# A change to a kernel

A Trainium2 kernel in Tile. Each change is traced through the code before it is run; then its result is given, and at the end why.

## The inputs

From the reference program:

~~~python
D_MODEL = 2048
BATCH = 1
SEQ = 256
DEPTH = 1
D_MIX = D_MODEL
RET_HEADS = 8
RET_DK = 128
RET_DV = 128
RET_QK_WIDTH = RET_HEADS * RET_DK
RET_WIDTH = RET_HEADS * RET_DV
RET_CHUNK = 128
SWA_HEADS = 16
SWA_KV_HEADS = 2
SWA_HEAD_DIM = 64
SWA_WIDTH = SWA_HEADS * SWA_HEAD_DIM
SWA_KV_WIDTH = SWA_KV_HEADS * SWA_HEAD_DIM
WINDOW = 128
MEM_LEN = 256
XA_HEADS = 4
XA_HEAD_DIM = D_MODEL // XA_HEADS
D_FF = 5632
ROPE_THETA = 10000.0
EPS = 1e-6
IN_SIZES = [RET_QK_WIDTH, RET_QK_WIDTH, RET_WIDTH, RET_WIDTH, SWA_WIDTH, SWA_KV_WIDTH, SWA_KV_WIDTH]
IN_COLS = sum(IN_SIZES)
IN_SPLITS = [int(v) for v in np.cumsum(IN_SIZES)[:-1]]
kernel_name = "hymba_retention_swa_macaron_block"
_drawn_inputs = setup_inputs
def setup_inputs(seed: int = 0) -> dict:
    key = jax.random.key(seed)
    ks = jax.random.split(key, 24)
    f32 = jnp.float32
    L, D = DEPTH, D_MODEL
    def w(k, shape, fan_in):
        return jax.random.normal(k, shape, f32) * (fan_in ** -0.5)
    def gain(k, shape):
        return 1.0 + 0.02 * jax.random.normal(k, shape, f32)
    return {
        "x": jax.random.normal(ks[0], (BATCH, SEQ, D), f32),
        "mem": jax.random.normal(ks[1], (BATCH, MEM_LEN, D), f32),
        "ffn1_norm": gain(ks[2], (L, D)),
        "ffn1_w_gate": w(ks[3], (L, D, D_FF), D),
        "ffn1_w_up": w(ks[4], (L, D, D_FF), D),
        "ffn1_w_down": w(ks[5], (L, D_FF, D), D_FF),
        "mix_norm": gain(ks[6], (L, D)),
        "w_in": w(ks[7], (L, D, IN_COLS), D),
        "ret_gn_gain": gain(ks[8], (L, RET_WIDTH)),
        "swa_sinks": 0.5 * jax.random.normal(ks[9], (L, SWA_HEADS), f32),
        "w_out": w(ks[10], (L, D_MIX, D), D_MIX),
        "xa_norm": gain(ks[11], (L, D)),
        "mem_norm": gain(ks[12], (L, D)),
        "xa_wq": w(ks[13], (L, D, D), D),
        "xa_wkv": w(ks[14], (L, D, 2 * D), D),
        "xa_wo": w(ks[15], (L, D, D), D),
        "ffn2_norm": gain(ks[16], (L, D)),
        "ffn2_w_gate": w(ks[17], (L, D, D_FF), D),
        "ffn2_w_up": w(ks[18], (L, D, D_FF), D),
        "ffn2_w_down": w(ks[19], (L, D_FF, D), D_FF),
        "final_norm": gain(ks[20], (D,)),
    }
def setup_inputs(seed=0):
    import zlib
    import numpy as np
    out = dict(_drawn_inputs(seed))
    spreads = {}
    factors = {'ffn1_norm': 5.414,
     'mix_norm': 3.41,
     'ret_gn_gain': 7.801,
     'swa_sinks': 62.656,
     'xa_norm': 8.0,
     'mem_norm': 8.0,
     'ffn2_norm': 7.964,
     'final_norm': 8.242}
    for name, (base, spread) in spreads.items():
        noise = np.random.default_rng([zlib.crc32(name.encode()), seed]).standard_normal(out[name].shape)
        drawn = base * np.exp(spread * noise) if base else spread * noise
        out[name] = __import__('jax').numpy.asarray(drawn.astype(out[name].dtype))
    for name, factor in factors.items():
        out[name] = (out[name] * factor).astype(out[name].dtype)
    return out
~~~

## The kernel

This version passes the check below. Parts that the changes do not touch are left out, as marked.

~~~python
import math
from contextlib import ExitStack
import numpy as np
import concourse.bass as bass
import concourse.tile as tile
from concourse import mybir
from concourse.masks import make_identity
from concourse._compat import with_exitstack
F32 = mybir.dt.float32
F32R = mybir.dt.float32r
AF = mybir.ActivationFunctionType
ALU = mybir.AluOpType
AX = mybir.AxisListType
P = 128
S = 256
D = 2048
DFF = 5632
KD = D // P
RH = 8
SH = 16
EPS = 1e-6
NEG = -3.0e38
C_COSR, C_SINR, C_COSS, C_SINS, C_MASK, C_END = 0, 256, 512, 640, 768, 1024
G_FFN1, G_MIX, G_XA, G_MEM, G_FFN2, G_GN = 0, 16, 32, 48, 64, 80
LOOKAHEAD = 3
AHEAD = 4
TAIL = 4
WARM = 9
FIRST = 16
TURN = 5
SWA_EVERY = 5
@with_exitstack
def decoder_block(ctx: ExitStack, tc: tile.TileContext, a: dict, out: bass.AP):
    nc = tc.nc
    const = ctx.enter_context(tc.tile_pool(name="const", bufs=1))
    wpool = ctx.enter_context(tc.tile_pool(name="wpool", bufs=4))
    work = ctx.enter_context(tc.tile_pool(name="work", bufs=1))
    small = ctx.enter_context(tc.tile_pool(name="small", bufs=8))
    dram = ctx.enter_context(tc.tile_pool(name="dram", bufs=4, space=bass.MemoryType.DRAM))
    ps_acc = ctx.enter_context(tc.tile_pool(name="ps_acc", bufs=2, space=bass.MemoryType.PSUM))
    ps_tmp = ctx.enter_context(tc.tile_pool(name="ps_tmp", bufs=4, space=bass.MemoryType.PSUM))
    uid = [0]
    def nm(s):
        uid[0] += 1
        return f"{s}_{uid[0]}"
    def blk(dt=F32R):
        return work.tile([P, 4, 2, S], dt, tag="blk", name=nm("blk"), bufs=13)
    def t2k(dt=F32):
        return work.tile([P, 512], dt, tag="t2k", name=nm("t2k"), bufs=10)
    def tmp_ps(dt=F32):
        return ps_tmp.tile([P, 512], dt, tag="tmp", name=nm("tmp"))
    def sm(n, tag="sm"):
        return small.tile([P, n], F32, tag=tag, name=nm(tag))
    def copy(dst, src, **kw):
        return nc.scalar.activation(dst, src, AF.Copy, **kw)
    def halves(hi, lo, src):
        copy(hi, src)
        nc.vector.tensor_tensor(lo, src, hi, ALU.subtract)
    hT = [const.tile([P, 4, S], F32, tag=f"h{b}", name=f"h{b}") for b in range(4)]
    gains = const.tile([P, 88], F32, tag="gains", name="gains")
    ident = const.tile([P, P], F32, tag="ident", name="ident")
    ctab = const.tile([P, C_END], F32, tag="ctab", name="ctab")
    sinks = const.tile([P, SH], F32, tag="sinks", name="sinks")
    mhalf = const.tile([P, 4], F32, tag="mhalf", name="mhalf")
    nc.scalar.dma_start(hT[0][:, :1, :], a["x"][:P, :1, :])
    nc.scalar.dma_start(gains, a["gains"])
    make_identity(nc, ident)
    nc.vector.memset(mhalf, -0.5)
    ones = const.tile([P, P], F32, tag="ones", name="ones")
    nc.vector.memset(ones, 1.0)
    warm = tmp_ps()
    for _ in range(WARM):
        nc.tensor.matmul(warm[:, :P], ident, ident, start=True, stop=True)
    st = {}
    units = []
    tasks = []
    clock = [0]
    def later(delay, fn):
        tasks.append((clock[0] + delay, len(tasks), fn))
    def when(ready, delay, fn):
        def attempt():
            if ready():
                fn()
            else:
                later(1, attempt)
        later(delay, attempt)
    def order(after, ins):
        tc.add_manual_dep(
            ins, after.name,
            mybir.DependencyInfo(mybir.DependencyClass.NoSync, mybir.DependencyReason.DATA),
            reason="program order",
        )
    anchored = (mybir.EngineType.PE, mybir.EngineType.Activation, mybir.EngineType.DVE)
    seen = [0, {}]
    def look():
        known = nc.cur_bb.bb.instructions
        for ins in known[seen[0] :]:
            seen[1][ins.engine] = ins
        seen[0] = len(known)
        return dict(seen[1])
    def run(x):
        tasks.remove(x)
        last = look()
        at = seen[0]
        x[2]()
        for ins in nc.cur_bb.bb.instructions[at:]:
            if ins.engine in anchored and ins.engine in last:
                order(last[ins.engine], ins)
    def run_due():
        while True:
            due = [x for x in tasks if x[0] <= clock[0]]
            if not due:
                return
            run(min(due, key=lambda x: (x[0], x[1])))
    def run_until(ready):
        while not ready():
            run(min(tasks, key=lambda x: (x[0], x[1])))
    class Unit:
        def __init__(self, w, index, n, lhs, done, blocks, per_half=False, pair=False):
            self.w, self.n, self.lhs, self.done = w[2 * index : 2 * index + 2] if pair else w[index], n, lhs, done
            self.blocks, self.per_half, self.pair = list(blocks), per_half, pair
            self.then = None
            units.append(self)
# ... lines 124 to 131 left out
    def together():
        units[-2].then = units[-1]
# ... lines 134 to 146 left out
    def load(w, piece, count):
        wf = wpool.tile([P, 2, 1024], F32, tag="wf", name=nm("wf"), bufs=3)
        nc.sync.dma_start(wf[:, :count, :], w[piece : piece + count].rearrange("c p n -> p c n"))
        return [wf[:, i, :] for i in range(count)]
    def load_pair(w, piece):
        wf = wpool.tile([P, 2, 1024], F32, tag="wf", name=nm("wf"), bufs=3)
        nc.sync.dma_start(wf, w[:, piece].rearrange("f p n -> p f n"))
        v = wf.rearrange("p f (k n) -> p k f n", n=S)
        return [v[:, 2 * i : 2 * i + 2] for i in range(2)]
    def split(wf, n, parts, after=None):
        wh, wl = (wpool.tile([P, 1024], F32R, tag=x, name=nm(x)) for x in ("wh", "wl"))
# ... lines 158 to 169 left out
    def pin(engines=None):
        prev = {}
        for ins in nc.cur_bb.bb.instructions:
            if engines is not None and ins.engine not in engines:
                continue
            if ins.engine in prev:
                order(prev[ins.engine], ins)
            prev[ins.engine] = ins
    def run_stream():
# ... lines 179 to 181 left out
        for i in range(0, FIRST, 4):
            if i == 0:
                both, dst = [], []
                for u, _, _, piece, _, _ in steps[:2]:
                    wf = wpool.tile([P, 2, 1024], F32, tag="wf", name=nm("wf"), bufs=3)
# ... lines 187 to 209 left out
        def prepare(upto):
            fetch(upto)
            while nxt[0] < min(upto, len(steps)):
# ... lines 213 to 217 left out
                nxt[0] += 1
        def by_tokens(u, acc, x, wh, wl, ks, t, first, last):
            ts = slice(t * P, (t + 1) * P)
            o = acc[:, t, : u.n]
            for i, k in enumerate(ks):
                three(
                    o, x[:, k, 0, ts], x[:, k, 1, ts], wh[:, i, :], wl[:, i, :],
                    first and i == 0, last and i == len(ks) - 1,
                )
        held = []
        for at, (u, b, ks, _, first, last) in enumerate(steps):
# ... lines 229 to 240 left out
            if first:
                u.acc = [ps_acc.tile([P, 2, 512], F32, tag="acc", name=nm("acc"))] * 2
                if u.per_half:
                    u.acc[1] = ps_acc.tile([P, 2, 512], F32, tag="acc", name=nm("acc"))
# ... lines 245 to 257 left out
            if last:
                if u.per_half:
                    u.done(u.acc[0], 0)
                    for y in held:
                        by_tokens(*y)
                    u.done(u.acc[1], 1)
                else:
                    u.done(u.acc[0])
        run_until(lambda: not tasks)
        pin([mybir.EngineType.SP])
    def split_turned(tp, gcol):
        x = blk()
        for b in range(2):
            v = tp[b].rearrange("p (k s) -> p k s", k=2)
            if gcol is None:
                ks = slice(2 * b, 2 * b + 2)
                halves(x[:, ks, 0, :], x[:, ks, 1, :], v)
            else:
                gained(x[:, 2 * b : 2 * b + 2], v, gcol + 2 * b)
        return x
    def gained(x, v, gcol):
        for k in range(v.shape[1]):
            g = gains[:, gcol + k : gcol + k + 1]
            copy(x[:, k, 0, :], v[:, k, :], scale=g)
            nc.vector.scalar_tensor_tensor(x[:, k, 1, :], v[:, k, :], g, x[:, k, 0, :], ALU.mult, ALU.subtract)
    class Norm:
        def __init__(self, gcol, name, delay, spread=False):
            self.gcol, self.delay, self.spreads = gcol, delay, spread
            self.blocks = {}
            self.rs = const.tile([P, 2], F32, tag=name, name=name)
            self.sums = self.rows = None
            self.left = 4
            self.ready = False
        def block(self, b, src):
            self.some(b, src, 0)
        def some(self, b, src, k):
            if b not in self.blocks:
                self.blocks[b] = blk()
            x = self.blocks[b]
            for v in src:
                gained(x[:, k : k + v.shape[1]], v, self.gcol + 4 * b + k)
                k += v.shape[1]
        def stat(self, src):
            for v in src:
                for k in range(0, v.shape[1], 2):
                    y = t2k()
                    nc.scalar.activation(y.rearrange("p (k s) -> p k s", k=2), v[:, k : k + 2, :], AF.Square)
                    if self.sums is None:
                        self.sums = y
                    else:
                        nc.vector.tensor_tensor(self.sums, self.sums, y, ALU.add)
            self.left -= 1
            if self.left == 0:
                later(self.delay, self.finish)
        def finish(self):
            x = self.sums
            nc.vector.tensor_tensor(x[:, :S], x[:, :S], x[:, S:], ALU.add)
            tp = tmp_ps()
            for t in range(2):
                nc.tensor.matmul(tp[:, t : t + 1], x[:, t * P : (t + 1) * P], ones[:, :1], start=True, stop=True)
            ms = sm(2, "ms")
            nc.vector.tensor_scalar(ms, tp[:, :2], 1.0 / D, EPS, ALU.mult, ALU.add)
            nc.gpsimd.tensor_tensor(self.rs, ms, mhalf[:, :2], ALU.pow)
            self.ready = True
            if self.spreads:
                later(3, self.spread)
        def spread(self):
            tp = tmp_ps()
            for t in range(2):
                rep = t2k()[:, :P]
                nc.vector.tensor_scalar(rep, ones, self.rs[:, t : t + 1], None, ALU.mult)
                nc.tensor.transpose(tp[:, t * P : (t + 1) * P], rep, ident)
            self.rows = work.tile([P, S], F32, tag="rows", name=nm("rows"), bufs=1)
            copy(self.rows, tp[:, :S])
        def scale(self, t):
            return self.rs[:, t : t + 1]
        def spread_over(self, x):
            run_until(lambda: self.rows is not None)
            r = self.rows.rearrange("p (o s) -> p o s", o=1).broadcast_to([P, 2, S])
            nc.vector.tensor_tensor(x, x, r, ALU.mult)
    def squares_of(x):
        return x if len(x.shape) == 4 else x.rearrange("p (q g j) -> p q g j", q=4, g=4)
    def cross(src, then, room=None, delay=TURN):
        room = [None, None] if room is None else room
        boxes = []
        out = []
        sq = [t2k() for _ in src]
        for x, v in zip(sq, src):
            nc.vector.transpose(x.rearrange("p (g q j) -> p q g j", g=4, q=4), squares_of(v))
        def write():
            for x in sq:
                boxes.append(dram.tile([P, 512], F32, tag="box", name=nm("box")))
                nc.sync.dma_start(boxes[-1], x)
        def read():
            for box, dst in zip(boxes, room):
                dst = t2k() if dst is None else dst
                far = box.rearrange("(i r) (g n) -> g r i n", i=4, g=4)
                for g in range(4):
                    nc.sync.dma_start(dst[32 * g : 32 * g + 32, :].rearrange("p (i n) -> p i n", i=4), far[g])
                out.append(dst.rearrange("p (i q j) -> p q i j", i=4, q=4))
        later(1, write)
        later(2, read)
        later(delay, lambda: then(out))
    def halves_of(out, x):
        for t in range(2):
            hi, lo = (x[:, :, c, t * P : (t + 1) * P].rearrange("p q (a j) -> p q a j", a=4) for c in range(2))
            halves(hi, lo, out[t])
        return x
    def three(o, ah, al, bh, bl, start, stop):
        nc.tensor.matmul(o, ah, bh, start=start, stop=False)
        nc.tensor.matmul(o, ah, bl, start=False, stop=False)
        nc.tensor.matmul(o, al, bh, start=False, stop=stop)
    def to_h(w, lhs, factor, blocks, norm=None, then=None):
        def done(acc, b):
            def add(out):
                for t in range(2):
                    v = hT[b][:, :, t * P : (t + 1) * P].rearrange("p q (a j) -> p q a j", a=4)
                    nc.vector.tensor_tensor(v, v, out[t], ALU.add)
                if norm is not None:
                    norm.block(b, [hT[b]])
                    norm.stat([hT[b]])
                if then is not None:
                    then(b)
            if factor == 1.0:
                cross([acc[:, t, :] for t in range(2)], add)
            else:
                s = [t2k() for _ in range(2)]
                for t in range(2):
                    copy(s[t], acc[:, t, :], scale=factor)
                cross(s, add, s)
        for b in range(4):
            Unit(w, b, 512, lhs, lambda acc, b=b: done(acc, b), blocks, pair=True)
    def ffn(norm, w_gate, w_up, down):
        gated = {}
        made = {}
        acts = {}
        def gate_done(b):
            def done(acc):
                assert norm.ready
                gated[b] = [t2k() for _ in range(2)]
                for t in range(2):
                    nc.scalar.activation(gated[b][t], acc[:, t, :], AF.Silu, scale=norm.scale(t))
            return done
        def up_done(b):
            def done(acc):
                s = gated.pop(b)
                for t in range(2):
                    nc.vector.scalar_tensor_tensor(s[t], acc[:, t, :], norm.scale(t), s[t], ALU.mult, ALU.mult)
                def made(out):
                    acts[b] = halves_of(out, blk())
                cross(s, made, s)
            return done
        for g, fbs in enumerate((range(0, 6), range(6, 11))):
            for b in fbs:
                Unit(w_gate, b, 512, norm.blocks, gate_done(b), range(4), pair=True)
                Unit(w_up, b, 512, norm.blocks, up_done(b), range(4), pair=True)
                if b == 0 and norm is not n1:
                    together()
            down(g, acts, fbs)
    n1 = Norm(G_FFN1, "n1", 2)
    for b in range(4):
# ... lines 419 to 422 left out
        later(4 * b + 2 * (b < 3), lambda b=b: n1.stat([hT[b]]))
    def load_x(b, lo, hi):
        nc.sync.dma_start(hT[b][:, lo:hi, :], a["x"][b * P : (b + 1) * P, lo:hi, :])
    def load_tables():
        nc.sync.dma_start(ctab, a["ctab"])
        nc.sync.dma_start(sinks, a["sinks"])
    later(24, load_tables)
    nmix = Norm(G_MIX, "nmix", 3, spread=True)
    def near_mix(b):
        if b == 0:
            st["dmat"] = blk(F32).rearrange("p k c s -> p (k c) s")
            nc.sync.dma_start(st["dmat"], a["dmat"].rearrange("p (n s) -> p n s", n=RH))
    def ffn1_down(g, acts, fbs):
        if g == 0:
            to_h(a["ffn1_w_down"], acts, 0.5, fbs)
        else:
            to_h(a["ffn1_w_down"], acts, 0.5, fbs, nmix, near_mix)
    ffn(n1, a["ffn1_w_gate"], a["ffn1_w_up"], ffn1_down)
    mixT = {}
    def rope(x, t, nh, dst):
        c, s1, s2 = (
            ctab[:, at + t * 64 : at + t * 64 + w].rearrange("p (o d) -> p o d", o=1).broadcast_to([P, nh, w])
# ... lines 445 to 451 left out
    def scaled(acc, t, n, norm):
        x = t2k()
        copy(x[:, :n], acc[:, t, :n], scale=norm.scale(t))
        return x
    def skv_done(acc):
        box = blk().rearrange("p k c s -> p (k c s)")
# ... lines 458 to 460 left out
        for t in range(2):
# ... lines 462 to 466 left out
            kd.append(r)
        def turned():
            tp = tmp_ps()
            for g in range(2):
                for t in range(2):
                    nc.tensor.transpose(
                        tp[:, g * S + t * P : g * S + (t + 1) * P], kd[t][:, g, :, :].rearrange("p c d -> p (c d)"),
                        ident,
                    )
            halves(st["k"][:, :, 0, :], st["k"][:, :, 1, :], tp.rearrange("p (g s) -> p g s", g=2))
        later(4, turned)
    def swa_group(g, t, heads, q, probs):
        nh = len(heads)
        nkey = (t + 1) * P
        per = S // nkey
        s = t2k()
        sv3 = s.rearrange("p (n k) -> p n k", n=nh)
        mask = ctab[:, C_MASK + S - nkey : C_MASK + S].rearrange("p (o k) -> p o k", o=1).broadcast_to([P, per, nkey])
        for b in range(2):
            ps = tmp_ps().rearrange("p (n c k) -> p n c k", n=per, c=2)
            for n in range(per):
                nc.tensor.matmul(
                    ps[:, n, :, :], q[:, heads[b * per + n], t * P : (t + 1) * P], st["k"][:, g, :, :nkey],
                    start=True, stop=True,
                )
            sb = sv3[:, b * per : (b + 1) * per, :]
            nc.vector.scalar_tensor_tensor(sb, ps[:, :, 0, :], 64 ** -0.5, mask, ALU.mult, ALU.add)
            nc.vector.scalar_tensor_tensor(sb, ps[:, :, 1, :], 64 ** -0.5, sb, ALU.mult, ALU.add)
        h0 = g * 8 + heads[0]
        sk = sinks[:, h0 : h0 + nh]
        m, nmx, den, es = (sm(4, x)[:, :nh] for x in ("m", "nmx", "den", "es"))
        nc.vector.tensor_reduce(m, sv3, AX.X, ALU.max)
        nc.vector.tensor_tensor(m, m, sk, ALU.max)
        nc.vector.tensor_scalar(nmx, m, -1.0, None, ALU.mult)
        nc.vector.tensor_tensor(es, sk, m, ALU.subtract)
        for n in range(nh):
            nc.scalar.activation(sv3[:, n, :], sv3[:, n, :], AF.Exp, bias=nmx[:, n : n + 1], accum_out=den[:, n : n + 1])
        nc.scalar.activation(es, es, AF.Exp)
        nc.vector.tensor_tensor(den, den, es, ALU.add)
        nc.vector.reciprocal(den, den)
        nc.vector.tensor_tensor(
            sv3, sv3, den.rearrange("p (n o) -> p n o", o=1).broadcast_to([P, nh, nkey]), ALU.mult
        )
        def second(out):
            if not probs:
                if t == 0:
                    probs.append([t2k(F32R).rearrange("p (n s) -> p n s", n=4) for _ in range(2)])
                else:
                    x = blk().rearrange("p k c s -> p k (c s)").rearrange("p k (n s) -> p k n s", n=4)
                    probs.extend([x[:, 2 * kb, :, :], x[:, 2 * kb + 1, :, :]] for kb in range(2))
            ns = slice(heads[0] % 4, heads[0] % 4 + nh)
            for kb in range(t + 1):
                hi, lo = probs[kb]
                halves(*(y[:, ns, :].rearrange("p n (a j) -> p n a j", a=4) for y in (hi, lo)), out[0][:, kb :: t + 1])
            if ns.stop == 4:
                later(4, lambda: swa_values(g, t, heads[-1] // 4, probs))
        cross([s], second, [s])
    def swa_values(g, t, u, probs):
        o = tmp_ps()
        for odd in range(2):
            od = o[:64, odd * S : (odd + 1) * S]
            for kb in range(t + 1):
                ph, pl = (x[:, odd::2, :] for x in probs[kb])
                vh, vl = (st["v"][:, kb, c, g * 64 : (g + 1) * 64] for c in range(2))
                three(od, vh, vl, ph, pl, kb == 0, kb == t)
        x = st["swa"][g][:, 2 * u : 2 * u + 2, :, t * P : (t + 1) * P]
        for odd in range(2):
            rows = slice(odd * 64, odd * 64 + 64)
            halves(x[rows, :, 0, :], x[rows, :, 1, :], o[:64, odd * S : (odd + 1) * S].rearrange("p (k s) -> p k s", k=2))
        st["swa_left"] -= 1
        if st["swa_left"] == 0:
            mixT[2], mixT[3] = st["swa"]
    def sq_done(g):
        def done(acc):
            if g == 0:
                st["swa"] = [blk() for _ in range(2)]
                st["swa_left"] = 8
            q = blk().rearrange("p k c s -> p (k c) s")
            rs = [t2k() for _ in range(2)]
            for t in range(2):
                x = scaled(acc, t, 512, nmix)
                rope(x.rearrange("p (n d) -> p n d", n=8), t, 8, rs[t].rearrange("p (n d) -> p n d", n=8))
            def turned(out):
                for t in range(2):
                    for odd in range(2):
                        hi, lo = (
                            q[64 * c : 64 * c + 64, odd::2, t * P : (t + 1) * P].rearrange("p n (a j) -> p n a j", a=4)
                            for c in range(2)
                        )
                        halves(hi, lo, out[t][64 * odd : 64 * odd + 64])
                for b in range(2):
                    groups(b)
            def groups(b):
                probs = []
                for t, heads, p in (
                    (0, range(4 * b, 4 * b + 4), []),
                    (1, range(4 * b, 4 * b + 2), probs),
                    (1, range(4 * b + 2, 4 * b + 4), probs),
                ):
                    st["swa_at"] = max(st.get("swa_at", 0) + SWA_EVERY, clock[0] + 1)
                    later(st["swa_at"] - clock[0], lambda t=t, heads=tuple(heads), p=p: swa_group(g, t, heads, q, p))
            cross(rs, turned, rs)
        return done
    def rqk_done(g, which):
        def done(acc):
            def finish(out):
                if "rot" not in st:
                    st["rot"] = ctab[:, C_COSR : C_COSR + 512].rearrange("p (c s) -> p c s", c=2)
                    nmix.spread_over(st["rot"])
                if which == 0:
                    st["qk"] = blk(F32)
                qk = st["qk"]
                for t in range(2):
                    x = out[t]
                    cos, sin = (
                        st["rot"][:, c, t * P : (t + 1) * P].rearrange("p (o a j) -> p o a j", o=1, a=4)
                        .broadcast_to([P, 4, 4, 32]) for c in range(2)
                    )
                    r = squares_of(t2k())
                    nc.vector.tensor_tensor(r[:64], x[64:], sin[64:], ALU.mult)
                    nc.vector.tensor_tensor(r[64:], x[:64], sin[:64], ALU.mult)
                    nc.vector.tensor_tensor(x, x, cos, ALU.mult)
                    dst = qk[:, :, which, t * P : (t + 1) * P].rearrange("p q (a j) -> p q a j", a=4)
                    nc.vector.tensor_tensor(dst, x, r, ALU.add)
                if which == 1:
                    for i in range(4):
                        later(2 + i // 2, lambda i=i: ret_scores(g, i, qk))
            cross([acc[:, t, :] for t in range(2)], finish)
        return done
    def ret_scores(g, i, qk):
        ps = tmp_ps()
        nc.tensor.matmul(ps[:, :S], qk[:, i, 1, :P], qk[:, i, 0, :], start=True, stop=True)
        nc.tensor.matmul(ps[:, S : S + P], qk[:, i, 1, P:], qk[:, i, 0, P:], start=True, stop=True)
        sT = t2k()
        dm = st["dmat"][:, g * 4 + i, :]
        nc.vector.tensor_tensor(sT[:, :S], ps[:, :S], dm, ALU.mult)
        nc.vector.tensor_tensor(sT[:, S : S + P], ps[:, S : S + P], dm[:, :P], ALU.mult)
        st["sT", g, i] = sT
    def rv_done(g):
        def done(acc):
            v = [scaled(acc, t, 512, nmix) for t in range(2)]
            st["ret"] = v
            def half(t):
                o = tmp_ps()
                for i in range(4):
                    sT = st["sT", g, i]
                    cols = slice(i * P, (i + 1) * P)
                    if t == 0:
                        nc.tensor.matmul(o[:, cols], sT[:, :P], v[0][:, cols], start=True, stop=True)
                    else:
                        nc.tensor.matmul(o[:, cols], sT[:, P:S], v[0][:, cols], start=True, stop=False)
                        nc.tensor.matmul(o[:, cols], sT[:, S : S + P], v[1][:, cols], start=False, stop=True)
                mv = sm(8, "mv")
                rs = sm(4, "gnr")
                ve = sm(4, "gnv")
                for i in range(4):
                    bs = sm(6, "bs")
                    nc.vector.bn_stats(bs, o[:, i * P : (i + 1) * P])
                    nc.vector.bn_aggr(mv[:, 2 * i : 2 * i + 2], bs)
                mv3 = mv.rearrange("p (n c) -> p n c", c=2)
                nc.vector.tensor_scalar(ve, mv3[:, :, 1], EPS, None, ALU.add)
                nc.gpsimd.tensor_tensor(rs, ve, mhalf, ALU.pow)
                for i in range(4):
                    cols = slice(i * P, (i + 1) * P)
                    nc.vector.tensor_scalar(
                        v[t][:, cols], o[:, cols], mv[:, 2 * i : 2 * i + 1], rs[:, i : i + 1],
                        ALU.subtract, ALU.mult,
                    )
            later(4, lambda: half(1))
            later(5, lambda: half(0))
        return done
    def rg_done(g):
        def done(acc):
            ret = st["ret"]
            for t in range(2):
                sg = t2k()
                nc.scalar.activation(sg, acc[:, t, :], AF.Silu, scale=nmix.scale(t))
                nc.vector.tensor_tensor(ret[t], ret[t], sg, ALU.mult)
            def turned(out):
                x = blk()
                for t in range(2):
                    for k in range(4):
                        hi, lo = (
                            x[:, k, c, t * P : (t + 1) * P].rearrange("p (a j) -> p a j", a=4) for c in range(2)
                        )
                        g1 = gains[:, G_GN + 4 * g + k : G_GN + 4 * g + k + 1]
                        copy(hi, out[t][:, k], scale=g1)
                        nc.vector.scalar_tensor_tensor(lo, out[t][:, k], g1, hi, ALU.mult, ALU.subtract)
                mixT[g] = x
            cross(ret, turned)
        return done
    Unit(a["w_in_skv"], 0, 256, nmix.blocks, skv_done, range(4))
    for g in range(2):
        Unit(a["w_in_sq"], g, 512, nmix.blocks, sq_done(g), range(4))
        if g == 0:
            together()
    for g in range(2):
        for which in range(2):
            Unit(a["w_in_rqk"], which * 2 + g, 512, nmix.blocks, rqk_done(g, which), range(4), pair=True)
        Unit(a["w_in_rvg"], g, 512, nmix.blocks, rv_done(g), range(4))
        Unit(a["w_in_rvg"], 2 + g, 512, nmix.blocks, rg_done(g), range(4))
    nxa = Norm(G_XA, "nxa", 4)
    nmem = Norm(G_MEM, "nmem", 4)
    keys, vals, xo = {}, {}, {}
    def mem_block(b):
        if b % 2 == 0:
            st["mem"] = blk(F32).rearrange("p k c s -> p (k c) s")
        m = st["mem"][:, 4 * (b % 2) : 4 * (b % 2) + 4, :]
        nc.sync.dma_start(m, a["mem"][b * P : (b + 1) * P])
        def made():
            nmem.block(b, [m])
            nmem.stat([m])
        later(3, made)
    def out_done(b):
        nxa.stat([hT[b]])
        if b == 0:
            for b in range(4):
                later(1 + 4 * b, lambda b=b: mem_block(b))
    to_h(a["w_out"], mixT, 1.0, (0, 2, 3, 1), None, out_done)
    units[-4].then = units[-3]
    def k_done(i):
        put = put_done(nmem, keys, i)
        def done(acc):
            put(acc)
            if i == 0:
                for b in range(4):
                    later(2 + 3 * b, lambda b=b: nxa.block(b, [hT[b]]))
        return done
    def put_done(norm, dst, i, then=None):
        def done(acc):
            s = [scaled(acc, t, 512, norm) for t in range(2)]
            def made(out):
                dst[i] = halves_of(out, blk())
                if then is not None:
                    later(1, then)
            cross(s, made, s)
        return done
    def v_done(i):
        def done(acc):
            v = blk().rearrange("p k c s -> p (k c s)").rearrange("p (c t n) -> p c t n", c=2, t=2)
            for t in range(2):
                copy(v[:, 0, t, :], acc[:, t, :], scale=nmem.scale(t))
                nc.vector.scalar_tensor_tensor(
                    v[:, 1, t, :], acc[:, t, :], nmem.scale(t), v[:, 0, t, :], ALU.mult, ALU.subtract
                )
            vals[i] = v
            later(2, lambda: values(i))
        return done
# ... lines 715 to 717 left out
    queries, probs_of = {}, {}
    def attend(i):
        q, k = queries[i], keys[i]
        ps = tmp_ps()
        for t in range(2):
            ts = slice(t * P, (t + 1) * P)
            for d in range(4):
                three(
                    ps[:, t * S : (t + 1) * S], q[:, d, 0, ts], q[:, d, 1, ts], k[:, d, 0, :], k[:, d, 1, :],
                    d == 0, d == 3,
                )
        m, den = sm(2, "xm"), sm(2, "xden")
        p = t2k()
        nc.vector.tensor_reduce(m, ps.rearrange("p (t k) -> p t k", t=2), AX.X, ALU.max)
        nc.vector.tensor_scalar(m, m, -xscale, None, ALU.mult)
        for t in range(2):
            nc.scalar.activation(
                p[:, t * S : (t + 1) * S], ps[:, t * S : (t + 1) * S], AF.Exp,
                bias=m[:, t : t + 1], scale=xscale, accum_out=den[:, t : t + 1],
            )
        nc.vector.reciprocal(den, den)
        for t in range(2):
            ts = slice(t * S, (t + 1) * S)
            nc.vector.tensor_scalar(p[:, ts], p[:, ts], den[:, t : t + 1], None, ALU.mult)
        def probs(out):
            if i % 2 == 0:
                st["probs"] = blk().rearrange("p k c s -> p k (c s)")
            probs_of[i] = [st["probs"][:, 2 * (i % 2) + c, :] for c in range(2)]
            for t in range(2):
                hi, lo = (x.rearrange("p (m t a j) -> p t m a j", m=2, t=2, a=4)[:, t] for x in probs_of[i])
                halves(hi, lo, out[0][:, 2 * t : 2 * t + 2])
        cross([p], probs, [p])
    def values(i):
        v = vals[i]
        ph, pl = probs_of[i]
        o = [tmp_ps() for _ in range(2)]
        for d in range(4):
            ds = slice(d * P, (d + 1) * P)
            for mt in range(2):
                ms = slice(mt * S, (mt + 1) * S)
                three(
                    o[d // 2][:, (d % 2) * S : (d % 2) * S + S], v[:, 0, mt, ds], v[:, 1, mt, ds],
                    ph[:, ms], pl[:, ms], mt == 0, mt == 1,
                )
        xo[i] = split_turned(o, None)
    for i in range(4):
        Unit(a["xa_wq"], i, 512, nxa.blocks, put_done(nxa, queries, i, lambda i=i: attend(i)), range(4), pair=True)
    for i in range(4):
        Unit(a["xa_wv"], i, 512, nmem.blocks, v_done(i), range(4))
    n2 = Norm(G_FFN2, "n2", 4)
    to_h(a["xa_wo"], xo, 1.0, range(4), n2, lambda b: begin_ffn2(b))
    units[-3].then, units[-4].then = None, units[-3]
    h = []
    parts = const.tile([P, 2, 5], F32, tag="parts", name="parts")
    frs = const.tile([P, 2], F32, tag="frs", name="frs")
    fgain = {}
    def turn_h(b):
        if b == 0:
            h.extend(blk(F32).rearrange("p k c s -> p (k c s)") for _ in range(2))
        def made(out):
            for t in range(2):
                copy(squares_of(h[t][:, b * 512 : (b + 1) * 512]), out[t])
        cross([hT[b][:, :, t * P : (t + 1) * P].rearrange("p q (a j) -> p q a j", a=4) for t in range(2)], made)
    def squares(part, src):
        junk = t2k()
        nc.scalar.activation(junk[:, : src.shape[-1]], src, AF.Square, accum_out=part)
# ... lines 784 to 791 left out
    def add_down(acc, t, at, width, a0=0):
        hs = h[t][:, at : at + width]
        nc.vector.scalar_tensor_tensor(hs, acc[:, t, a0 : a0 + width], 0.5, hs, ALU.mult, ALU.add)
        return hs
    def first_down(nb, acc):
        for t in range(2):
            add_down(acc, t, nb * 512, 512)
# ... lines 799 to 806 left out
    def very_last(acc, t):
# ... lines 808 to 810 left out
        rs = frs[:, t : t + 1]
# ... lines 812 to 815 left out
        for b in (1, 0, 3, 2):
            o = t2k()
            hs = h[t][:, b * 512 : (b + 1) * 512]
            if b == 3:
                nc.vector.scalar_tensor_tensor(o, hs, rs, fgain[3], ALU.mult, ALU.mult)
            elif b == 1:
                nc.vector.tensor_scalar(o, hs, rs, None, ALU.mult)
            else:
                copy(o, hs, scale=rs)
            nc.sync.dma_start(out[t * P : (t + 1) * P, b * 512 : (b + 1) * 512], o)
    def begin_ffn2(b):
        if b == 3:
            for b in range(4):
                later(6 + 4 * b, lambda b=b: turn_h(b))
    ffn(n2, a["ffn2_w_gate"], a["ffn2_w_up"], ffn2_down)
    run_stream()
def _tables():
    f = np.float32
    pos = np.arange(S, dtype=f)
    cols = np.zeros((P, C_END), f)
    for d, cc, cs in ((128, C_COSR, C_SINR), (64, C_COSS, C_SINS)):
        inv = f(10000.0) ** (-np.arange(0, d, 2, dtype=f) / f(d))
        ang = pos[:, None] * inv[None, :]
        cos, sin = np.cos(ang), np.sin(ang)
        cos = np.concatenate([cos, cos], axis=1)
        if d == 128:
            cols[:, cc : cc + S] = cos.T
            cols[:, cs : cs + S] = np.concatenate([sin, -sin], axis=1).T
        else:
            sin = np.concatenate([-sin, sin], axis=1)
            cols[:, cc : cc + P] = np.concatenate([cos[:P], cos[P:]], axis=1)
            cols[:, cs : cs + P] = np.concatenate([sin[:P], sin[P:]], axis=1)
    q = np.arange(P)[:, None]
    k = np.arange(P)[None, :]
    cols[:, C_MASK : C_MASK + P] = np.where(k > q, 0.0, NEG)
    cols[:, C_MASK + P : C_MASK + S] = np.where(k <= q, 0.0, NEG)
    j = np.arange(P)[:, None].astype(np.float64)
    c = np.arange(S)[None, :].astype(np.float64)
    dmat = np.zeros((P, RH * S), f)
    for n in range(RH):
        lg = np.log1p(-np.exp2(-5.0 - n))
        dmat[:, n * S : (n + 1) * S] = np.where(c >= j, np.exp(np.maximum(c - j, 0.0) * lg), 0.0) * 128.0 ** -0.5
    return cols, dmat
def _pieces(w, n):
    k = 1024 // n
    return w.reshape(w.shape[0] // (k * P), k, P, w.shape[1] // n, n).transpose(3, 0, 2, 1, 4).reshape(
        w.shape[1] // n, -1, P, 1024
    )
def _turned(x):
    return x.T.reshape(4, 4, P, S).transpose(0, 2, 1, 3).reshape(4 * P, 4, S)
def kernel(**inputs):
# ... lines 867 to 891 left out
    aps = {
        k[3:]: nc.dram_tensor(k, v.shape, mybir.dt.from_np(v.dtype), kind="ExternalInput").ap()
        for k, v in arrays.items()
    }
    out = nc.dram_tensor("out", (S, D), F32, kind="ExternalOutput").ap()
# ... lines 897 to 901 left out
~~~

## The check

Each version is built for the chip and then run in the instruction-level simulator with its race detector on. The run must end, and the outputs must be finite and agree with the reference within bounds. A version can fail by a data race, a semaphore race, a deadlock, NaN or inf, wrong values, a read of memory that it has not written, or a refusal by the build. The simulator fills memory that was never written with NaN and refuses most reads of bytes that still belong to an earlier tile. Tile gives a tile its slot at its first write; tiles of one tag take their slots in the order in which the code first writes them, while other ready work may be reordered; a deadlock over slots is found when the kernel is built.

## Change 1, to the kernel above

~~~diff
--- before.py
+++ after.py
@@ -27,7 +27,7 @@
 TAIL = 4
 WARM = 9
 FIRST = 16
-TURN = 5
+TURN = 6
 SWA_EVERY = 5
 @with_exitstack
 def decoder_block(ctx: ExitStack, tc: tile.TileContext, a: dict, out: bass.AP):
@@ -46,7 +46,7 @@
     def blk(dt=F32R):
         return work.tile([P, 4, 2, S], dt, tag="blk", name=nm("blk"), bufs=13)
     def t2k(dt=F32):
-        return work.tile([P, 512], dt, tag="t2k", name=nm("t2k"), bufs=10)
+        return work.tile([P, 512], dt, tag="t2k", name=nm("t2k"), bufs=5)
     def tmp_ps(dt=F32):
         return ps_tmp.tile([P, 512], dt, tag="tmp", name=nm("tmp"))
     def sm(n, tag="sm"):
@@ -66,7 +66,7 @@
     nc.scalar.dma_start(gains, a["gains"])
     make_identity(nc, ident)
     nc.vector.memset(mhalf, -0.5)
-    ones = const.tile([P, P], F32, tag="ones", name="ones")
+    ones = const.tile([P, 1], F32, tag="ones", name="ones")
     nc.vector.memset(ones, 1.0)
     warm = tmp_ps()
     for _ in range(WARM):
@@ -265,15 +265,11 @@
                     u.done(u.acc[0])
         run_until(lambda: not tasks)
         pin([mybir.EngineType.SP])
-    def split_turned(tp, gcol):
+    def split_turned(tp):
         x = blk()
         for b in range(2):
-            v = tp[b].rearrange("p (k s) -> p k s", k=2)
-            if gcol is None:
-                ks = slice(2 * b, 2 * b + 2)
-                halves(x[:, ks, 0, :], x[:, ks, 1, :], v)
-            else:
-                gained(x[:, 2 * b : 2 * b + 2], v, gcol + 2 * b)
+            ks = slice(2 * b, 2 * b + 2)
+            halves(x[:, ks, 0, :], x[:, ks, 1, :], tp[b].rearrange("p (k s) -> p k s", k=2))
         return x
     def gained(x, v, gcol):
         for k in range(v.shape[1]):
@@ -314,7 +310,7 @@
             nc.vector.tensor_tensor(x[:, :S], x[:, :S], x[:, S:], ALU.add)
             tp = tmp_ps()
             for t in range(2):
-                nc.tensor.matmul(tp[:, t : t + 1], x[:, t * P : (t + 1) * P], ones[:, :1], start=True, stop=True)
+                nc.tensor.matmul(tp[:, t : t + 1], x[:, t * P : (t + 1) * P], ones, start=True, stop=True)
             ms = sm(2, "ms")
             nc.vector.tensor_scalar(ms, tp[:, :2], 1.0 / D, EPS, ALU.mult, ALU.add)
             nc.gpsimd.tensor_tensor(self.rs, ms, mhalf[:, :2], ALU.pow)
@@ -322,13 +318,17 @@
             if self.spreads:
                 later(3, self.spread)
         def spread(self):
-            tp = tmp_ps()
+            rep = t2k()[:, :S]
             for t in range(2):
-                rep = t2k()[:, :P]
-                nc.vector.tensor_scalar(rep, ones, self.rs[:, t : t + 1], None, ALU.mult)
-                nc.tensor.transpose(tp[:, t * P : (t + 1) * P], rep, ident)
-            self.rows = work.tile([P, S], F32, tag="rows", name=nm("rows"), bufs=1)
-            copy(self.rows, tp[:, :S])
+                nc.vector.tensor_scalar(rep[:, t * P : (t + 1) * P], ones.broadcast_to([P, P]), self.rs[:, t : t + 1], None, ALU.mult)
+            def turned():
+                tp = tmp_ps()
+                for t in range(2):
+                    ts = slice(t * P, (t + 1) * P)
+                    nc.tensor.transpose(tp[:, ts], rep[:, ts], ident)
+                self.rows = work.tile([P, S], F32, tag="rows", name=nm("rows"), bufs=1)
+                copy(self.rows, tp[:, :S])
+            later(2, turned)
         def scale(self, t):
             return self.rs[:, t : t + 1]
         def spread_over(self, x):
@@ -337,27 +337,20 @@
             nc.vector.tensor_tensor(x, x, r, ALU.mult)
     def squares_of(x):
         return x if len(x.shape) == 4 else x.rearrange("p (q g j) -> p q g j", q=4, g=4)
-    def cross(src, then, room=None, delay=TURN):
-        room = [None, None] if room is None else room
-        boxes = []
-        out = []
-        sq = [t2k() for _ in src]
-        for x, v in zip(sq, src):
-            nc.vector.transpose(x.rearrange("p (g q j) -> p q g j", g=4, q=4), squares_of(v))
+    def cross(src, then, delay=TURN):
+        z = work.tile([P, 2, 512], F32, tag="t4k", name=nm("t4k"), bufs=3)
+        for t, v in enumerate(src):
+            nc.vector.transpose(z[:, t, :].rearrange("p (g q j) -> p q g j", g=4, q=4), squares_of(v))
+        box = dram.tile([2 * P, 512], F32, tag="box", name=nm("box"))
         def write():
-            for x in sq:
-                boxes.append(dram.tile([P, 512], F32, tag="box", name=nm("box")))
-                nc.sync.dma_start(boxes[-1], x)
+            nc.sync.dma_start(box.rearrange("(t p) n -> p t n", t=2), z)
         def read():
-            for box, dst in zip(boxes, room):
-                dst = t2k() if dst is None else dst
-                far = box.rearrange("(i r) (g n) -> g r i n", i=4, g=4)
-                for g in range(4):
-                    nc.sync.dma_start(dst[32 * g : 32 * g + 32, :].rearrange("p (i n) -> p i n", i=4), far[g])
-                out.append(dst.rearrange("p (i q j) -> p q i j", i=4, q=4))
+            far = box.rearrange("(i r) (g n) -> g r i n", r=32, g=4)
+            for g in range(4):
+                nc.gpsimd.dma_start(z[32 * g : 32 * g + 32].rearrange("p t (i n) -> p (t i) n", i=4), far[g])
         later(1, write)
         later(2, read)
-        later(delay, lambda: then(out))
+        later(delay, lambda: then([z[:, t, :].rearrange("p (i q j) -> p q i j", i=4, q=4) for t in range(2)]))
     def halves_of(out, x):
         for t in range(2):
             hi, lo = (x[:, :, c, t * P : (t + 1) * P].rearrange("p q (a j) -> p q a j", a=4) for c in range(2))
@@ -384,7 +377,7 @@
                 s = [t2k() for _ in range(2)]
                 for t in range(2):
                     copy(s[t], acc[:, t, :], scale=factor)
-                cross(s, add, s)
+                cross(s, add)
         for b in range(4):
             Unit(w, b, 512, lhs, lambda acc, b=b: done(acc, b), blocks, pair=True)
     def ffn(norm, w_gate, w_up, down):
@@ -405,7 +398,7 @@
                     nc.vector.scalar_tensor_tensor(s[t], acc[:, t, :], norm.scale(t), s[t], ALU.mult, ALU.mult)
                 def made(out):
                     acts[b] = halves_of(out, blk())
-                cross(s, made, s)
+                cross(s, made)
             return done
         for g, fbs in enumerate((range(0, 6), range(6, 11))):
             for b in fbs:
@@ -475,14 +468,23 @@
                     )
             halves(st["k"][:, :, 0, :], st["k"][:, :, 1, :], tp.rearrange("p (g s) -> p g s", g=2))
         later(4, turned)
-    def swa_group(g, t, heads, q, probs):
+    def swa_group(g, t, heads, q):
         nh = len(heads)
         nkey = (t + 1) * P
         per = S // nkey
         s = t2k()
         sv3 = s.rearrange("p (n k) -> p n k", n=nh)
         mask = ctab[:, C_MASK + S - nkey : C_MASK + S].rearrange("p (o k) -> p o k", o=1).broadcast_to([P, per, nkey])
-        for b in range(2):
+        if t == 1:
+            ps = tmp_ps().rearrange("p (n k) -> p n k", n=nh)
+            for n in range(nh):
+                for c in range(2):
+                    nc.tensor.matmul(
+                        ps[:, n, :], q[:, heads[n], P:], st["k"][:, g, c, :], start=c == 0, stop=c == 1
+                    )
+            mask = ctab[:, C_MASK : C_MASK + S].rearrange("p (o k) -> p o k", o=1).broadcast_to([P, nh, S])
+            nc.vector.scalar_tensor_tensor(sv3, ps, 64 ** -0.5, mask, ALU.mult, ALU.add)
+        for b in range(0 if t == 1 else 2):
             ps = tmp_ps().rearrange("p (n c k) -> p n c k", n=per, c=2)
             for n in range(per):
                 nc.tensor.matmul(
@@ -507,20 +509,37 @@
         nc.vector.tensor_tensor(
             sv3, sv3, den.rearrange("p (n o) -> p n o", o=1).broadcast_to([P, nh, nkey]), ALU.mult
         )
+        return s
+    def swa_pair(g, t, groups, q):
+        ss = []
+        def group(heads):
+            ss.append(swa_group(g, t, heads, q))
+            if len(ss) == 2:
+                cross(ss, second)
         def second(out):
-            if not probs:
+            x = blk().rearrange("p k c s -> p k (c s)").rearrange("p k (n s) -> p k n s", n=4)
+            for j in range(2):
+                y = out[j]
                 if t == 0:
-                    probs.append([t2k(F32R).rearrange("p (n s) -> p n s", n=4) for _ in range(2)])
+                    halves(*(x[:, 2 * j + c].rearrange("p n (a j) -> p n a j", a=4) for c in range(2)), y)
                 else:
-                    x = blk().rearrange("p k c s -> p k (c s)").rearrange("p k (n s) -> p k n s", n=4)
-                    probs.extend([x[:, 2 * kb, :, :], x[:, 2 * kb + 1, :, :]] for kb in range(2))
-            ns = slice(heads[0] % 4, heads[0] % 4 + nh)
-            for kb in range(t + 1):
-                hi, lo = probs[kb]
-                halves(*(y[:, ns, :].rearrange("p n (a j) -> p n a j", a=4) for y in (hi, lo)), out[0][:, kb :: t + 1])
-            if ns.stop == 4:
-                later(4, lambda: swa_values(g, t, heads[-1] // 4, probs))
-        cross([s], second, [s])
+                    for kb in range(2):
+                        halves(
+                            *(
+                                x[:, 2 * kb + c, 2 * j : 2 * j + 2, :].rearrange("p n (a j) -> p n a j", a=4)
+                                for c in range(2)
+                            ),
+                            y[:, kb::2],
+                        )
+            pairs = [[x[:, 2 * kb, :, :], x[:, 2 * kb + 1, :, :]] for kb in range(2)]
+            if t == 0:
+                for j in range(2):
+                    later(3 + j, lambda j=j: swa_values(g, t, groups[j][-1] // 4, pairs[j : j + 1]))
+            else:
+                later(3, lambda: swa_values(g, t, groups[0][-1] // 4, pairs))
+        for heads in groups:
+            st["swa_at"] = max(st.get("swa_at", 0) + SWA_EVERY, clock[0] + 1)
+            later(st["swa_at"] - clock[0], lambda heads=heads: group(heads))
     def swa_values(g, t, u, probs):
         o = tmp_ps()
         for odd in range(2):
@@ -529,17 +548,19 @@
                 ph, pl = (x[:, odd::2, :] for x in probs[kb])
                 vh, vl = (st["v"][:, kb, c, g * 64 : (g + 1) * 64] for c in range(2))
                 three(od, vh, vl, ph, pl, kb == 0, kb == t)
+        if g not in st["swa"]:
+            st["swa"][g] = blk()
         x = st["swa"][g][:, 2 * u : 2 * u + 2, :, t * P : (t + 1) * P]
         for odd in range(2):
             rows = slice(odd * 64, odd * 64 + 64)
             halves(x[rows, :, 0, :], x[rows, :, 1, :], o[:64, odd * S : (odd + 1) * S].rearrange("p (k s) -> p k s", k=2))
         st["swa_left"] -= 1
         if st["swa_left"] == 0:
-            mixT[2], mixT[3] = st["swa"]
+            mixT[2], mixT[3] = st["swa"][0], st["swa"][1]
     def sq_done(g):
         def done(acc):
             if g == 0:
-                st["swa"] = [blk() for _ in range(2)]
+                st["swa"] = {}
                 st["swa_left"] = 8
             q = blk().rearrange("p k c s -> p (k c) s")
             rs = [t2k() for _ in range(2)]
@@ -554,18 +575,10 @@
                             for c in range(2)
                         )
                         halves(hi, lo, out[t][64 * odd : 64 * odd + 64])
+                swa_pair(g, 0, (range(0, 4), range(4, 8)), q)
                 for b in range(2):
-                    groups(b)
-            def groups(b):
-                probs = []
-                for t, heads, p in (
-                    (0, range(4 * b, 4 * b + 4), []),
-                    (1, range(4 * b, 4 * b + 2), probs),
-                    (1, range(4 * b + 2, 4 * b + 4), probs),
-                ):
-                    st["swa_at"] = max(st.get("swa_at", 0) + SWA_EVERY, clock[0] + 1)
-                    later(st["swa_at"] - clock[0], lambda t=t, heads=tuple(heads), p=p: swa_group(g, t, heads, q, p))
-            cross(rs, turned, rs)
+                    swa_pair(g, 1, (range(4 * b, 4 * b + 2), range(4 * b + 2, 4 * b + 4)), q)
+            cross(rs, turned)
         return done
     def rqk_done(g, which):
         def done(acc):
@@ -590,7 +603,7 @@
                     nc.vector.tensor_tensor(dst, x, r, ALU.add)
                 if which == 1:
                     for i in range(4):
-                        later(2 + i // 2, lambda i=i: ret_scores(g, i, qk))
+                        later(4 + i // 2, lambda i=i: ret_scores(g, i, qk))
             cross([acc[:, t, :] for t in range(2)], finish)
         return done
     def ret_scores(g, i, qk):
@@ -699,7 +712,7 @@
                 dst[i] = halves_of(out, blk())
                 if then is not None:
                     later(1, then)
-            cross(s, made, s)
+            cross(s, made)
         return done
     def v_done(i):
         def done(acc):
@@ -740,13 +753,16 @@
             ts = slice(t * S, (t + 1) * S)
             nc.vector.tensor_scalar(p[:, ts], p[:, ts], den[:, t : t + 1], None, ALU.mult)
         def probs(out):
-            if i % 2 == 0:
-                st["probs"] = blk().rearrange("p k c s -> p k (c s)")
-            probs_of[i] = [st["probs"][:, 2 * (i % 2) + c, :] for c in range(2)]
-            for t in range(2):
-                hi, lo = (x.rearrange("p (m t a j) -> p t m a j", m=2, t=2, a=4)[:, t] for x in probs_of[i])
-                halves(hi, lo, out[0][:, 2 * t : 2 * t + 2])
-        cross([p], probs, [p])
+            w = blk().rearrange("p k c s -> p k (c s)")
+            for j in range(2):
+                probs_of[i - 1 + j] = [w[:, 2 * j + c, :] for c in range(2)]
+                for t in range(2):
+                    hi, lo = (x.rearrange("p (m t a j) -> p t m a j", m=2, t=2, a=4)[:, t] for x in probs_of[i - 1 + j])
+                    halves(hi, lo, out[j][:, 2 * t : 2 * t + 2])
+        if i % 2 == 0:
+            st["p"] = p
+        else:
+            cross([st["p"], p], probs)
     def values(i):
         v = vals[i]
         ph, pl = probs_of[i]
@@ -759,7 +775,7 @@
                     o[d // 2][:, (d % 2) * S : (d % 2) * S + S], v[:, 0, mt, ds], v[:, 1, mt, ds],
                     ph[:, ms], pl[:, ms], mt == 0, mt == 1,
                 )
-        xo[i] = split_turned(o, None)
+        xo[i] = split_turned(o)
     for i in range(4):
         Unit(a["xa_wq"], i, 512, nxa.blocks, put_done(nxa, queries, i, lambda i=i: attend(i)), range(4), pair=True)
     for i in range(4):
@@ -826,7 +842,7 @@
     def begin_ffn2(b):
         if b == 3:
             for b in range(4):
-                later(6 + 4 * b, lambda b=b: turn_h(b))
+                later(19 + 16 * b, lambda b=b: turn_h(b))
     ffn(n2, a["ffn2_w_gate"], a["ffn2_w_up"], ffn2_down)
     run_stream()
 def _tables():
~~~

### Trace

1. The diff in order.
 - `TURN` goes from 5 to 6. Tag `t2k` (2 KiB slots) goes from `bufs=10` to `bufs=5`.
 - `ones` shrinks to `[P, 1]`; `finish` uses it whole.
 - `split_turned` loses `gcol`; its caller in `values` follows.
 - `spread` fills one `rep` tile, then transposes two clocks later.
 - `cross` uses a new tag `t4k` (`[P, 2, 512]`, `bufs=3`), one DRAM `box` of `[256, 512]`, one SP store and four gpsimd loads back into `z`; `room` is gone from every caller.
 - `swa_group` at `t == 1` accumulates two matmuls per head; `swa_pair` joins two groups in one `cross` and one `blk`.
 - `st["swa"]` becomes a dict filled on demand.
 - `ret_scores` moves from `later(2 + i // 2)` to `later(4 + i // 2)`.
 - `attend` crosses `p` in pairs; `turn_h` moves to `19 + 16 * b`.

2. SBUF space, per partition, in bytes.
 - Printed const tiles: 16384 + 352 + 512 + 4096 + 64 + 32 + 512 (`ones`) + 5 norms x 32 + 64 + 32 = 22208.
 - `blk` 13 x 8192 = 106496; `t2k` 20480; `wf` 24576; `wh` and `wl` 32768; `rows` 1024; eleven small tags x 8 x 32 = 2816.
 - Before: 210368. The change adds 12288 for `t4k` and removes 10240 and about 480, giving 211936. The Trainium skill's SBUF page puts the usable amount at about 208 KiB, that is 212992.
 - It fits by about 900 bytes on printed lines; the omitted lines (where `fgain` is filled, for example) may add tiles and cannot be counted.

3. `cross` indices. `box.rearrange("(t p) n -> p t n", t=2)` puts row `t*128 + p`. `far` splits 256 rows as `(i r)` with `r=32`, so `i = 4t + i'` and `far[g]` is `[32, 8, 128]`. The destination `"p t (i n) -> p (t i) n"` has steps 512 and 128, which merge since 4 x 128 = 512, giving `[32, 8, 128]`. Shapes agree. Is overwriting `z` with the loads hazardous? The store reads `z`, and the loads write `z` and read `box`; both are tracked tiles, so Tile places the waits. Plain loads from gpsimd are legal.

4. `swa_group` at `t == 1`. `ps` is `[P, 2, 256]`, one bank. For head 0, `c=0` starts and `c=1` adds; then head 1's start clears the bank's written bits, but head 0's sum is finished and its data stay. The sum is q·k_hi + q·k_lo, which the earlier code added on VectorE. The mask is 256 wide, matching each head.

5. `swa_pair`. At `t == 0`, `x[:, 2*j + c]` is `[P, 4, 128]` and `y` is `[P, 4, 4, 32]`, which match. `pairs[j:j+1]` hands `swa_values` one block, and `kb` runs over 0 only. At `t == 1`, group j fills heads `2j:2j+2` of both key blocks from `y[:, kb::2]`, two slices each. All four heads are written before the read at `later(3)`. `st["swa"][g]` is made before its first use, and `swa_left` counts 2 g x (2 + 2) = 8, as set.

6. `attend` pairs. For i=0 the tile `p` waits in `st["p"]`; for i=1 `probs` sets `probs_of[0]` and `probs_of[1]`. `values(i)` follows in the later `xa_wv` units, and the `p` of i=0 is held as one `t2k` slot only until the `cross` of i=1. `spread`: `rep` is written in full by two `tensor_scalar` calls before `turned`, and `self.rows` is still awaited by `run_until`. These names close.

7. `t2k` with five slots: which tiles of that tag must live together in retention? `rv_done(g)` writes `v = [scaled(acc, t, 512, nmix) for t in range(2)]`, and `scaled` does `x = t2k()`: two slots. `ret_scores(g, i, qk)` does `sT = t2k()` for i = 0..3: four slots. The slots come from the one shared tag `t2k`.

8. Can any of the six be freed before the others are needed?
 - `half(1)` runs first (`later(4)`), `half(0)` next (`later(5)`).
 - `half(1)` for i=0 reads `sT[:, P:S]`, `v[0]`, `sT[:, S : S + P]` and `v[1]`; i=3 reads the fourth `sT`.
 - `half(0)` then reads `sT[:, :P]` of all four and `v[0]`, so no `sT` is released by `half(1)`.
 - `half` writes its result back into `v[t]`, and `rg_done` reads both through `ret = st["ret"]`, so neither `v` is released before that unit.
 - Therefore six tiles must have been written and remain held when `half(1)` runs: 2 + 4 = 6 against `bufs=5`.

9. Does a different order help? Suppose the four `sT` come first: they take four slots, `v[0]` the fifth, and `v[1]` waits for a release. The first `sT` release needs `half(0)`, which is placed after `half(1)`, which needs `v[1]`. Suppose `v` comes first: the printed delays (finish at +6, scores at +10 and +11 after the key unit) point this way. Then three `sT` fit, the fourth waits for a slot, `half(1)` needs that fourth, and again no release precedes it. The cycle holds whatever the hidden step counts are. With ten slots the six fitted.

10. Other holders only add to it: `s` in `swa_group` keeps a slot for the first group of each pair until the second is done, and these run alongside retention at `SWA_EVERY` = 5.

11. Is the cycle met before anything else? Earlier phases need fewer: in the first FFN `gated` holds 2, `Norm.sums` 1 with one `y`, and `to_h`'s two `s` are released by the transposes inside `cross`. That is about five at most, each briefly held, so `t2k` itself is first over-committed in the mixer. `t4k` with 3 slots: a `cross` stays open 6 clocks, and up units appear two units apart; its exact overlap depends on the omitted step list and is left open. A shortage there would be the same kind of failure.

12. Weighing. The layouts, masks, names and accumulations traced close. The deciding fault is retention's six simultaneously live `t2k` tiles against five slots, certain on every schedule and found while slots are assigned at build. The only competing earlier refusal would be SBUF space, where the printed total fits by about 900 bytes. The forecast is a deadlock over `t2k` slots, with the first group's `half(1)` waiting for a tile that can never get its slot.

Verdict before the run: it deadlocks (chance of passing: 3 in 100).

### Result

The version deadlocked.

~~~text
DeadlockException: Deadlock detected!
Tile t2k_1040_6385 (needed by I-6386, InstTensorTensor from kernel.py::615) is waiting for a slot of tag 't2k' of pool 'work' (bufs=5); all of that tag's slots are held by t2k_1015_6279, t2k_1016_6281, t2k_1032_6347, t2k_1034_6353, t2k_1038_6379.
Tile tmp_1061_6479 (needed by I-6480, InstMatmult from kernel.py::628) is waiting for a slot of tag 'tmp' of pool 'ps_tmp' (bufs=4); all of that tag's slots are held by tmp_1039_6382, tmp_1044_6406, tmp_1055_6453, tmp_1056_6458.
If the tiles on a line above must be live at the same time, raise bufs= for their tag or give some of them another tag.
  line 913, in kernel: with tile.TileContext(nc) as tc:
~~~

## Trying a fix

Steps 7 to 9 found this fault. `t2k_1040`, first written at line 615, is the fourth `sT`; `t2k_1015` and `t2k_1016` are `v`, and `t2k_1032`, `t2k_1034` and `t2k_1038` the other `sT`. `tmp_1061` belongs to `half(0)`.

~~~diff
--- before.py
+++ after.py
@@ -611,5 +611,5 @@
         nc.tensor.matmul(ps[:, :S], qk[:, i, 1, :P], qk[:, i, 0, :], start=True, stop=True)
         nc.tensor.matmul(ps[:, S : S + P], qk[:, i, 1, P:], qk[:, i, 0, P:], start=True, stop=True)
-        sT = t2k()
+        sT = qk[:, i, :, :].rearrange("p c s -> p (c s)")
         dm = st["dmat"][:, g * 4 + i, :]
         nc.vector.tensor_tensor(sT[:, :S], ps[:, :S], dm, ALU.mult)
~~~

Each head's 512 columns of `qk` are dead once its two score matmuls have read them, so the masked scores go there: retention then holds two `t2k` slots, and SBUF grows by nothing, where `bufs=6` would pass 212992 on the printed count. Tile orders the overwrite behind both reads. The `qk` tile of tag `blk` lives about two clocks longer. A later shortage of `t2k`, `t4k` or `blk` that this deadlock hid remains the main risk. Chance of passing: 72 in 100.

The patched version read memory that it had not written, or went out of bounds.

~~~text
RuntimeError: Attempt to read data for sbuf tensor nmem_106 (id: 19) accessed memory that's uninitialized
~~~

### A second try, on top of the first

The first fault is gone: the build no longer deadlocks, and the run meets another fault. `nmem` names the `rs` tile of the memory norm. `finish` writes it; `scaled(acc, t, 512, norm)` in `put_done` reads it and, unlike `gate_done`, asserts no `norm.ready`. `finish` hangs on the first output block: `to_h` calls `out_done(0)` `TURN` clocks after the accumulator, `mem_block(3)` follows at 13, `made` at 3, `finish` at 4. That is 25 clocks with `TURN = 5` and 26 with `TURN = 6`. With a likely eight steps a unit and the first two output units interleaved, the first key unit ends about 25 clocks after block 0, so the lost clock puts its read before `finish` in program order. A repair through the delays must return at least that clock; the norm's own delay does it without moving loads or crossings.

~~~diff
--- before.py
+++ after.py
@@ -680,5 +680,5 @@
         Unit(a["w_in_rvg"], 2 + g, 512, nmix.blocks, rg_done(g), range(4))
     nxa = Norm(G_XA, "nxa", 4)
-    nmem = Norm(G_MEM, "nmem", 4)
+    nmem = Norm(G_MEM, "nmem", 2)
     keys, vals, xo = {}, {}, {}
     def mem_block(b):
~~~

The chain falls from 26 to 24 clocks, one fewer than in the version that passed, so `finish` again precedes the key unit's read. All four `stat` calls still come before it, and Tile orders the matmuls after the sums. `nxa`, `nmix` and `n2` have later first readers by the same count. The remaining risk is a wrong value or an early read further on, in the attention or the final blocks. Chance of passing: 82 in 100.

The patched version passed the check.

The run confirms that both patches together pass: in-place scores need no `t2k` slot, and `finish` again precedes the first reader. Each cures its fault for the check; no chip ran it. The eight steps a unit and the interleaving in the second cause, and the "two clocks longer" for `qk` in the first try, guess at left-out lines. `nmem` gives up two clocks between its last `stat` and `finish`; `bufs=5` and `TURN = 6` stay. `scaled` and `v_done` still deserve an `assert norm.ready`, which would catch such a read when built.

## Why change 1 failed

Two rules decide the case. A slot returns only after its tile's last use, by the code and the message; `bufs=10` protected retention before the change.

The second fault was hidden by the first. `later` fixes where instructions stand in the program, and Tile orders a read behind a write only if the write comes earlier there. A read placed before `finish` finds `rs` unwritten, and the simulator refuses it. Nothing in `put_done` waits for `norm.ready`; only the sum of the delays kept the order. Raising `TURN` from 5 to 6 lengthened the chain to `finish` by one clock and left the distance between the units as it was, so the margin that had sufficed was used up.

On a chip. The build stops while the instructions are being ordered, so no program exists and nothing reaches a chip.

The trace in hindsight. Steps 7 to 9 found the true cause of the deadlock. The tile counts are right, but "The cycle holds whatever the hidden step counts are" in step 9 and "certain on every schedule" in step 12 claim more than the code shows. `half(0)` uses no result of `half(1)`, and `run` ties a task only to the last earlier instruction of each engine, so early matmuls of `half(0)` could free an `sT` if they had a bank; here the `tmp` line shows that they had none.

The trace listed `TURN` going from 5 to 6 in step 1 but never followed that clock to the norms. It missed that the memory norm's `finish` would fall behind its first reader, which the run showed once the deadlock was gone.

Step 2's space total fits, since the patched version built with the same pools. Step 11 left `t4k` open; neither message lists a wait on that tag, and the patched version passed with its three slots and with `t2k` at five. Step 11's count of about five for earlier phases was rough and rested partly on left-out steps.

To carry over. When a change lowers `bufs` of a shared tag, count for each phase the tiles that must all be live before the first can be released, such as the two `v` and four `sT` here, and compare that with the new number. When it raises a shared delay such as `TURN`, add up each chain of `later` calls behind it and check that every result is still written before its first reader.
